# A change to a kernel

A Trainium2 kernel in raw Bass. Each change is traced through the code before it is run; then its result is given, and at the end why.

## The inputs

From the reference program:

~~~python
D_MODEL = 1024
BATCH = 1
SEQ = 256
DEPTH = 4
DEC_BATCH = 8
DEC_SEQ = 8
PAST_LEN = 1024
PAGE_SIZE = 128
N_MIXERS = 3
N_RWKV = (DEPTH + 2) // 3
N_MLA = (DEPTH + 1) // 3
N_MAMBA = DEPTH // 3
RW_HEAD = 64
RW_HEADS = D_MODEL // RW_HEAD
RW_DECAY_LORA = 64
RW_AAA_LORA = 64
RW_MV_LORA = 32
RW_GATE_LORA = 160
RW_LNX_EPS = 64e-5
MLA_HEADS = 16
MLA_Q_LORA = 512
MLA_KV_LORA = 256
MLA_NOPE = 64
MLA_ROPE = 32
MLA_V = 64
MLA_SCALE = 1.0 / math.sqrt(MLA_NOPE + MLA_ROPE)
ROPE_THETA = 10000.0
Q_BLOCK = 128
MB_INNER = 2 * D_MODEL
MB_HEAD = 64
MB_HEADS = MB_INNER // MB_HEAD
MB_GROUPS = 4
MB_STATE = 128
MB_CONV = 4
MB_CONV_DIM = MB_INNER + 2 * MB_GROUPS * MB_STATE
MB_IN_DIM = MB_INNER + MB_CONV_DIM + MB_HEADS
MB_CHUNK = 128
FFN_HIDDEN = 4 * D_MODEL
NORM_EPS = 1e-6
F32 = jnp.float32
kernel_name = 'hybrid_rwkv7_mla_mamba2_decode_step'
~~~

The reference program's inputs, by name, type and shape:

~~~text
x_prompt: float32 [1, 256, 1024]
x_sample: float32 [8, 8, 1024]
cache_mla_ckv: float32 [1, 80, 128, 256]
cache_mla_kpe: float32 [1, 80, 128, 32]
state_rwkv_wkv: float32 [2, 8, 16, 64, 64]
state_rwkv_shift: float32 [2, 8, 1024]
state_ssm: float32 [1, 8, 32, 64, 128]
state_conv: float32 [1, 8, 3, 3072]
page_table: int32 [8, 8]
norm_mix: float32 [4, 1024]
norm_ffn: float32 [4, 1024]
ffn_w1: float32 [4, 1024, 4096]
ffn_w2: float32 [4, 4096, 1024]
rwkv_mu: float32 [2, 6, 1024]
rwkv_w_rkv: float32 [2, 3, 1024, 1024]
rwkv_w0: float32 [2, 1024]
rwkv_w1: float32 [2, 1024, 64]
rwkv_w2: float32 [2, 64, 1024]
rwkv_a0: float32 [2, 1024]
rwkv_a1: float32 [2, 1024, 64]
rwkv_a2: float32 [2, 64, 1024]
rwkv_v0: float32 [1, 1024]
rwkv_v1: float32 [1, 1024, 32]
rwkv_v2: float32 [1, 32, 1024]
rwkv_g1: float32 [2, 1024, 160]
rwkv_g2: float32 [2, 160, 1024]
rwkv_k_k: float32 [2, 1024]
rwkv_k_a: float32 [2, 1024]
rwkv_r_k: float32 [2, 16, 64]
rwkv_lnx_w: float32 [2, 1024]
rwkv_lnx_b: float32 [2, 1024]
rwkv_w_o: float32 [2, 1024, 1024]
mla_w_in: float32 [1, 1024, 800]
mla_q_norm: float32 [1, 512]
mla_kv_norm: float32 [1, 256]
mla_w_uq: float32 [1, 512, 16, 96]
mla_w_uk: float32 [1, 256, 16, 64]
mla_w_uv: float32 [1, 256, 16, 64]
mla_qn_norm: float32 [1, 64]
mla_qr_norm: float32 [1, 32]
mla_kn_norm: float32 [1, 64]
mla_kr_norm: float32 [1, 32]
mla_w_o: float32 [1, 1024, 1024]
mamba_w_in: float32 [1, 1024, 5152]
mamba_conv_w: float32 [1, 4, 3072]
mamba_conv_b: float32 [1, 3072]
mamba_dt_bias: float32 [1, 32]
mamba_a_log: float32 [1, 32]
mamba_d: float32 [1, 32]
mamba_norm: float32 [1, 2048]
mamba_w_o: float32 [1, 2048, 1024]
~~~

## The kernel

This version passes the check below. Parts that the changes do not touch are left out, as marked.

~~~python
from contextlib import ExitStack
import numpy as np
import concourse.bass as bass
from concourse import mybir
from concourse.alu_op_type import AluOpType as ALU
F32 = mybir.dt.float32
F32R = mybir.dt.float32r
I32 = mybir.dt.int32
ACT = mybir.ActivationFunctionType
AX = mybir.AxisListType.X
P = 128
C = 1024
KT = C // P
TP, NB, TS = 256, 8, 8
T = TP + NB * TS
# ... lines 16 to 18 left out
CK = 64
# ... lines 20 to 26 left out
SPLIT = 3
ARENA = 35400
W = KT * T
# ... lines 30 to 90 left out
    add("eps", np.tile(np.float32([EPS, 64e-5, 64 * EPS]), (P, 1)))
# ... lines 92 to 130 left out
    def tick(self, *name, also=()):
        self.n += 1
        self.new[(self.key, name)] = self.n
        for other in also:
            self.new[(self.key, other)] = self.n
        return self.sem, 1
    def at(self, *name):
        if self.old is None:
            return self.sem, 1
        return self.sem, self.old[(self.key, name)]
# ... lines 141 to 146 left out
        self.hidden = sb("residual", [P, KT, T])
        self.normed = sb("normed", [P, KT * T])
        self.v_first = sb("v_first", [P, KT, T])
        self.ring = sb("weight_ring", [P, RING, 16, P])
        self.warm = sb("sqrt_table", [P, 8])
# ... lines 152 to 158 left out
        self.ps = ctx.enter_context(nc.psum_tensor("banks", [P, 8, 512], F32))
# ... lines 160 to 163 left out
    def const(self, name, rows=slice(0, P)):
        c, n = CONST_COLS[name]
        return self.consts[rows, c:c + n]
    def eps(self, i, rows=slice(0, P)):
        return self.const("eps", rows)[:, i:i + 1]
    def param(self, name, i=0, n=1):
        c, _ = PARAM_COLS[name]
        return self.params[:, c + i:c + i + n]
# ... lines 172 to 178 left out
    def at(self, offset, *shape, rows=P):
        n = int(np.prod(shape))
        assert offset + n <= self.arena_size, (offset, shape)
        a = self.arena[0:rows, offset:offset + n]
        if len(shape) == 2:
            a = a.rearrange("p (a b) -> p a b", a=shape[0])
        elif len(shape) == 3:
            a = a.rearrange("p (a b c) -> p a b c", a=shape[0], b=shape[1])
        return a
# ... lines 188 to 199 left out
    def bank(self, i, n=512):
        return self.ps[:, i, 0:n]
    def load_panels(self, sp, reader, first, count, others={}):
# ... lines 203 to 210 left out
            self.nc.tensor.matmul(self.bank(bank), self.const("ident"), self.consts[:, 0:512], start=True, stop=True)
# ... lines 212 to 224 left out
        ins = k.nc.tensor.matmul(out[w * a:w * a + w, :], k.const("ident", slice(base, base + 16))[:, h:h + 1].to_broadcast([16, w]), src,
                                 start=True, stop=True)
# ... lines 227 to 231 left out
        self.k, self.parts, self.act_did, self.pe_did, self.vec_did = k, parts, act_did, pe_did, vec_did
# ... lines 233 to 235 left out
    def hi(self, act, i):
        if i >= len(self.parts):
            return
        if i == 0 or self.parts[i][0] != self.parts[i - 1][0]:
            self.k.wait_panel(act, self.parts[i][0])
        if i >= SPLIT:
            act.wait_ge(*self.pe_did.at("part", i - SPLIT))
        self.k.nc.scalar.activation(self.k.w_hi[:, i % SPLIT], self.raw(i), ACT.Copy).then_inc(*self.act_did.tick("w_hi", i))
    def lo(self, vec, i):
        if i >= len(self.parts):
            return
        vec.wait_ge(*self.act_did.at("w_hi", i))
        last = i + 1 == len(self.parts) or self.parts[i + 1][0] != self.parts[i][0]
        self.k.nc.vector.tensor_tensor(self.k.w_lo[:, i % SPLIT], self.raw(i), self.k.w_hi[:, i % SPLIT].bitcast(F32), ALU.subtract)\
            .then_inc(*self.vec_did.tick("w_lo", i, also=[("panel", self.parts[i][0])] if last else []))
    def ready(self, pe, i):
        pe.wait_ge(*self.vec_did.at("w_lo", i))
    def product(self, out, i, t, x_hi, x_lo, start, stop):
        mm, k = self.k.nc.tensor.matmul, self.k
        hi, lo = k.w_hi[:, i % SPLIT, t, :], k.w_lo[:, i % SPLIT, t, :]
        mm(out, hi, x_hi, start=start, stop=False)
        mm(out, hi, x_lo, start=False, stop=False)
        return mm(out, lo, x_hi, start=False, stop=stop)
def round_act(k, act, act_did, vec_did, src, hi, n, name, step="xh"):
    for i in range(n):
        act.wait_ge(*vec_did.at(name, i))
        k.nc.scalar.activation(hi[:, i, :], src(i), ACT.Copy).then_inc(*act_did.tick(step, i))
def rest_vec(k, vec, act_did, vec_did, src, hi, lo, n, step="xl", of="xh", first=0):
    for i in range(first, n):
        vec.wait_ge(*act_did.at(of, i))
        k.nc.vector.tensor_tensor(lo[:, i, :], src(i), hi[:, i, :].bitcast(F32), ALU.subtract).then_inc(*vec_did.tick(step, i))
class Stats:
    def __init__(self, k, act_did, pe_did, vec_did):
        self.k, self.act_did, self.pe_did, self.vec_did = k, act_did, pe_did, vec_did
    def square(self, act, m):
        act.wait_ge(*self.vec_did.at("res", m))
        self.k.nc.scalar.activation(self.k.normed[:, m * T:(m + 1) * T], self.k.hidden[:, m, :], ACT.Square)\
            .then_inc(*self.act_did.tick("square", m))
# ... lines 274 to 286 left out
    k.nc.scalar.activation(rs, k.bank(7, T), ACT.Sqrt, bias=k.eps(0)).then_inc(*act_did.tick("root"))
# ... lines 288 to 290 left out
    k.nc.scalar.activation(rs, k.bank(7, T), ACT.Sqrt, bias=k.eps(0)).then_inc(*act_did.tick("root"))
# ... lines 292 to 310 left out
        k.nc.vector.tensor_tensor(xl[:, i, :], xt(i), xh[:, i, :].bitcast(F32), ALU.subtract).then_inc(*vec_did.tick("xl", i))
# ... lines 312 to 323 left out
    act_did, = k.tallies("act")
# ... lines 325 to 349 left out
        self.k, self.n0, self.split, self.pool_did = k, n0, split, pool_did
        self.last = l == DEPTH - 1
        self.act_did, self.pe_did, self.vec_did = split.act_did, split.pe_did, split.vec_did
        k.panel += PANELS_FFN
        self.late = Late(k, f"norm_ffn{l}", split.act_did, split.vec_did)
# ... lines 355 to 367 left out
        k, n0, split, late = self.k, self.n0, self.split, self.late
        act_did, pe_did, vec_did = self.act_did, self.pe_did, self.vec_did
# ... lines 370 to 413 left out
    def scalar(self, act, stored=None):
        k, n0, split, act_ring = self.k, self.n0, self.split, self.act_ring
        act_did, pe_did, vec_did = self.act_did, self.pe_did, self.vec_did
# ... lines 417 to 422 left out
        def square(m):
            act.wait_ge(*vec_did.at("fres", m))
            s.activation(k.normed[:, m * T:(m + 1) * T], k.hidden[:, m, :], ACT.Square).then_inc(*act_did.tick("fsquare", m))
# ... lines 426 to 450 left out
        k, n0, split, act_ring = self.k, self.n0, self.split, self.act_ring
        act_did, pe_did, vec_did = self.act_did, self.pe_did, self.vec_did
# ... lines 453 to 476 left out
                v.tensor_tensor(act_ring[:, m % 4, :], k.bank(m % 4, T), self.rs2, ALU.mult).then_inc(*vec_did.tick("scaled", m))
# ... lines 478 to 482 left out
def out_project_pe(k, pe, split, xh, xl, nk, ready, lead=0):
    per = nk // 8
    for m in range(lead):
        split.ready(pe, m)
    for t in range(8 if lead else 0):
        ready(pe, t)
        for m in range(lead):
            ins = split.product(k.bank(m, T), m, t, xh[:, t, :], xl[:, t, :], t == 0, t == 7)
            if t == 7:
                ins.then_inc(*split.pe_did.tick("part", m))
    for i in range(lead, KT * per):
        m, q = i // per, i % per
        split.ready(pe, i)
        if m >= 4 and q == 0:
            pe.wait_ge(*split.vec_did.at("res", m - 4))
        for t in range(8):
            f = 8 * q + t
            if m == 0 and not lead:
                ready(pe, f)
            ins = split.product(k.bank(m % 4, T), i, t, xh[:, f, :], xl[:, f, :], f == 0, f == nk - 1)
        ins.then_inc(*split.pe_did.tick("part", i))
def out_project_act(k, act, split, nk, late):
    per = nk // 8
    stats = Stats(k, split.act_did, split.pe_did, split.vec_did)
    for i in range(KT * per):
        split.hi(act, i + SPLIT)
        if i % per == per - 1 and i >= per:
            stats.square(act, i // per - 1)
            late.hi(act, i // per - 1)
    act.wait_ge(*split.vec_did.at("res", KT - 1))
    late.hi(act, KT - 1)
    stats.square(act, KT - 1)
def out_project_vec(k, vec, split, nk, late):
    per = nk // 8
    for i in range(KT * per):
        split.lo(vec, i + SPLIT)
        if i % per == per - 1:
            m = i // per
            vec.wait_ge(*split.pe_did.at("part", i))
            k.nc.vector.tensor_tensor(k.hidden[:, m, :], k.hidden[:, m, :], k.bank(m % 4, T), ALU.add)\
                .then_inc(*split.vec_did.tick("res", m))
            if m:
                late.lo(vec, m - 1)
    late.lo(vec, KT - 1)
class Late:
    def __init__(self, k, gain, act_did, vec_did):
        self.k, self.gain, self.act_did, self.vec_did = k, gain, act_did, vec_did
        self.xh, self.xl = k.rounded(0, KT, T), k.rounded(W, KT, T)
    def hi(self, act, m):
        self.k.nc.scalar.activation(self.xh[:, m, :], self.k.hidden[:, m, :], ACT.Copy, scale=self.k.param(self.gain, m))\
            .then_inc(*self.act_did.tick("late_hi", m))
    def lo(self, vec, m):
        vec.wait_ge(*self.act_did.at("late_hi", m))
        self.k.nc.vector.scalar_tensor_tensor(self.xl[:, m, :], self.k.hidden[:, m, :], self.k.param(self.gain, m),
                                              self.xh[:, m, :].bitcast(F32), ALU.mult, ALU.subtract)\
            .then_inc(*self.vec_did.tick("late_lo", m))
RW = dict(R=0, K=W, V=2 * W, LW=3 * W, A=4 * W, G=5 * W, DX=6 * W, MA=7 * W, MB=9 * W, LH=11 * W,
          BK=7 * W, AR=9 * W, TMP=11 * W, ZM=6 * W, BON=0, HG=5 * W, HB=5 * W + T, PC=5 * W + 2 * T)
def stage_rwkv_front(k, l, j):
    nc, io = k.nc, k.io
    act_did, pe_did, vec_did = k.tallies("act", "pe", "vec")
    moved = k.sem("shift_moved")
    stored = k.sem("shift_stored")
    res = j > 0
# ... lines 547 to 550 left out
    split = Split(k, [(p0 + n // 2 + (0 if n < 8 else 2 + j), n % 2) for n in range(24)], act_did, pe_did, vec_did)
    R, K, V, A, DX = (k.at(RW[n], KT, T) for n in ("R", "K", "V", "A", "DX"))
    LW, CUM, SG = (k.at(RW[n], KT, T) for n in ("LW", "G", "DX"))
    x = k.normed[:, :].rearrange("p (a b) -> p a b", a=KT)
    P_ = x
    AR, BK = k.at(RW["AR"], KT * NCK, P), k.at(RW["BK"], KT * NCK, P)
# ... lines 557 to 560 left out
    hi = {m: k.rounded(buf[m], KT, T) for m in buf}
    lo = {m: k.rounded(buf[m] + W, KT, T) for m in buf}
    hw, hg, hb = (k.arena[:, RW["LH"] + i * T:RW["LH"] + (i + 1) * T] for i in range(3))
    rs = k.arena[:, RW["DX"]:RW["DX"] + T]
# ... lines 565 to 582 left out
    part = {(what, m): 8 * a + m for a, what in enumerate("KRV") for m in range(KT)}
    mix_of = {"K": 1, "R": 0, "V": 2}
    with nc.Block() as block:
# ... lines 586 to 612 left out
            def rest(p, *tiles):
                for i in tiles or range(KT):
                    vec.wait_ge(*act_did.at("mix_hi", p, i))
                    v.tensor_tensor(lo[p][:, i, :], raw[p][:, i, :], hi[p][:, i, :].bitcast(F32), ALU.subtract)\
                        .then_inc(*vec_did.tick("mix_lo", p, i))
# ... lines 618 to 747 left out
        def _(pe):
# ... lines 749 to 767 left out
            for n, (what, m) in enumerate(plan):
# ... lines 769 to 797 left out
                elif what == "A":
                    ins = mm(out, k.tile(la, 8 + m)[64:128, :], hw[64:128, :], start=True, stop=True)
                    also = [("panel", la)] if m == KT - 1 else []
                elif what == "SG":
                    pe.wait_ge(*act_did.at("tile", tile["hb", 0]))
                    ins = mm(out, k.tile(lv, 8 + m)[32:64, :], hb[32:64, :], start=True, stop=True)
                    also = [("panel", lv)] if m == KT - 1 else []
                else:
# ... lines 806 to 811 left out
                    also = [("part", w)]
# ... lines 813 to 816 left out
        def _(act):
            s = nc.scalar
            s.activation(rs, k.bank(7, T), ACT.Sqrt, bias=k.eps(0)).then_inc(*act_did.tick("root"))
# ... lines 820 to 827 left out
            for n, (what, m) in enumerate(plan):
# ... lines 829 to 845 left out
                elif what in ("LW", "A", "SG"):
                    if what == "SG" and m == 0:
                        act.wait_ge(*vec_did.at("mix", 0, KT - 1))
                    dst, bias = {"LW": (LW, "w0"), "A": (A, "a0"), "SG": (SG, "v0")}[what]
# ... lines 850 to 882 left out
def stage_rwkv_scan(k, j):
    nc, io = k.nc, k.io
    act_did, pe_did, vec_did, pool_did = k.tallies("act", "pe", "vec", "pool")
    state_in = k.sem("state_in")
    stored = k.sem("state_stored")
    V = k.at(RW["V"], KT, T)
    AR = k.at(RW["AR"], KT * NCK, P)
    BK = k.at(RW["BK"], KT * NCK, P)
    Y = k.at(RW["K"], KT, T)
# ... lines 892 to 915 left out
    with nc.Block() as block:
        @block.sync
        def _(sp):
# ... lines 919 to 921 left out
            for i in range(2):
                fs = slice(4 * i * NB, 4 * (i + 1) * NB)
# ... lines 924 to 961 left out
                        ins = nc.tensor.transpose(k.ps[:, 4 * g, (f % 4) * P:(f % 4 + 1) * P], src, k.const("ident"))
# ... lines 963 to 1095 left out
        def _(vec):
# ... lines 1097 to 1103 left out
            for c in range(NCK):
# ... lines 1105 to 1123 left out
                        v.tensor_tensor(TT[g], TT[g], b3(g, 2)[:, 0:4, :], ALU.add).then_inc(*vec_did.tick("T", c, g, lev))
# ... lines 1125 to 1131 left out
                            v.tensor_copy(YM[g], b3(g, 1)[:, 0:4, :]).then_inc(*vec_did.tick("Y", c, g, lev))
# ... lines 1133 to 1147 left out
                for g in range(2):
                    fs = slice(4 * g, 4 * g + 4)
# ... lines 1150 to 1192 left out
def stage_rwkv_output(k, l, j, state_stored):
    nc = k.nc
    act_did, pe_did, vec_did, pool_did = k.tallies("act", "pe", "vec", "pool")
# ... lines 1196 to 1198 left out
    Y, BON, G = (k.at(RW[n], KT, T) for n in ("K", "BON", "V"))
    hg, hb = k.at(RW["HG"], T), k.at(RW["HB"], T)
    flat = lambda a: a.rearrange("p a b -> p (a b)")
    SQ, RS = k.at(RW["AR"], KT, T), k.at(RW["BK"], T, rows=16)
    yh, yl = k.rounded(RW["BK"] + W, KT, T), k.rounded(RW["BK"] + 2 * W, KT, T)
    split = out_split(k, p0, KT, act_did, pe_did, vec_did)
    halves = [(g, slice(4 * g, 4 * g + 4)) for g in range(2)]
    allbanks = k.ps[:, :, 0:T]
    ffn = Ffn(k, l, KT, split, pool_did)
    y_stored = k.sem("y_stored")
    with nc.Block() as block:
# ... lines 1210 to 1252 left out
            nc.scalar.activation(RS, k.bank(0, T)[0:16, :], ACT.Sqrt, bias=k.eps(1, slice(0, 16))).then_inc(*act_did.tick("root"))
# ... lines 1254 to 1257 left out
        def _(vec):
            v = nc.vector
            def gated(i):
                vec.wait_ge(*vec_did.at("b", i))
                vec.wait_ge(*act_did.at("gate", i))
                v.tensor_tensor(Y[:, i, :], Y[:, i, :], G[:, i, :], ALU.mult).then_inc(*vec_did.tick("gated", i))
            def rest(i):
                rest_vec(k, vec, act_did, vec_did, lambda m: Y[:, m, :], yh, yl, i + 1, first=i)
# ... lines 1266 to 1288 left out
HEADS = 16
# ... lines 1290 to 1295 left out
ML_SQ = ML["KN"] + 16 * 640
# ... lines 1297 to 1305 left out
def stage_mla_project(k, l):
    nc, io = k.nc, k.io
    act_did, pe_did, vec_did = k.tallies("act", "pe", "vec")
    landed = k.sem("mla_weights")
    stored = k.sem("mla_stored")
# ... lines 1311 to 1314 left out
    KN, VT = k.at(ML["KN"], KT, TP), k.at(ML["VT"], 2, C)
# ... lines 1316 to 1319 left out
    SQ = k.at(o + 7 * T, KT, T)
# ... lines 1321 to 1325 left out
    xh, xl = k.rounded(o + 15 * T, KT, T), k.rounded(o + 23 * T, KT, T)
# ... lines 1327 to 1333 left out
    split = Split(k, parts, act_did, pe_did, vec_did)
# ... lines 1335 to 1337 left out
    with nc.Block() as block:
# ... lines 1339 to 1350 left out
        def _(pe):
# ... lines 1352 to 1354 left out
            for n, (what, m) in enumerate(kinds):
# ... lines 1356 to 1372 left out
                also = []
                if what in ("qa", "c", "kp"):
# ... lines 1375 to 1379 left out
                    also = [("part", n)]
                elif what in ("qn", "qp"):
                    part = 7 + (n - 7) // 2
# ... lines 1383 to 1385 left out
                    if (n - 7) % 2 == 1:
                        also = [("part", part)]
# ... lines 1388 to 1510 left out
def stage_mla_prompt(k):
    nc, io = k.nc, k.io
    act_did, pe_did, vec_did, pool_did = k.tallies("act", "pe", "vec", "pool")
# ... lines 1514 to 1516 left out
    KN, VT, OT = k.at(ML["KN"], KT, TP), k.at(ML["VT"], 2, C), k.at(ML["OT"], KT, T)
# ... lines 1518 to 1521 left out
    pages, SQ = k.at(ML["KN"], 16, 640), k.at(ML_SQ, C)
# ... lines 1523 to 1529 left out
    with nc.Block() as block:
# ... lines 1531 to 1603 left out
        def _(pool):
# ... lines 1605 to 1607 left out
            for g in range(NG):
                if g >= 2:
                    pool.wait_ge(*pe_did.at("s", g - 2))
                for a in range(4):
                    rows = slice(32 * a, 32 * a + 32)
# ... lines 1613 to 1619 left out
        def _(vec):
            v = nc.vector
            def first(g):
# ... lines 1623 to 1644 left out
            for g in range(NG + 1):
# ... lines 1646 to 1649 left out
                if g == 2:
# ... lines 1651 to 1653 left out
                    for a in range(4):
                        rows = slice(32 * a, 32 * a + 32)
# ... lines 1656 to 1710 left out
def stage_mla_sample(k):
    nc, io = k.nc, k.io
    act_did, pe_did, vec_did, pool_did = k.tallies("act", "pe", "vec", "pool")
    landed = [k.sem("pages_a"), k.sem("pages_b")]
# ... lines 1715 to 1717 left out
    SQ = [k.at(ML_SQ + 1024 * i, HEADS, 64) for i in range(2)]
# ... lines 1719 to 1737 left out
    with nc.Block() as block:
# ... lines 1739 to 1754 left out
        def _(pe):
            mm = nc.tensor.matmul
            def tile(b, kt):
# ... lines 1758 to 1768 left out
                if kt < NPG:
# ... lines 1770 to 1774 left out
                    for half in range(2):
                        out, cols = k.ps[:, 2 * (q % 2) + half, :], slice(half * 512, half * 512 + 512)
                        for rc in range(2):
                            hi, lo = (c[q % 3][:, rc * P:(rc + 1) * P] for c in (ct_hi, ct_lo))
# ... lines 1779 to 1791 left out
                nc.tensor.transpose(k.ps[:, 6, 0:P], mx[:, 0:P], k.const("ident")).then_inc(*pe_did.tick("mt", b))
# ... lines 1793 to 1798 left out
            def spread(b):
                pe.wait_ge(*vec_did.at("diag", b))
                mm(k.ps[:, 6, P:2 * P], k.const("ones"), diag[:, 0:P], start=True, stop=True).then_inc(*pe_did.tick("mb", b))
            def values(b):
# ... lines 1803 to 1806 left out
                for part in range(2):
                    for kt in range(9):
                        rows = slice(0, P if kt < 8 else TS)
# ... lines 1810 to 1833 left out
        def _(act):
# ... lines 1835 to 1846 left out
            def root(q):
                act.wait_ge(*vec_did.at("ss", q))
                s.activation(ss[:, 32 + 16 * (q % 2):48 + 16 * (q % 2)], ss[:, 16 * (q % 2):16 * (q % 2) + 16], ACT.Sqrt,
                             bias=k.eps(2)).then_inc(*act_did.tick("root", q))
            for b in range(NB + 1):
                for kt in range(9):
                    if b < NB and kt < NPG:
# ... lines 1854 to 1861 left out
                        s.activation(SQ[q % 2].rearrange("p a b -> p (a b)"),
                                     k.ps[:, 2 * (q % 2):2 * (q % 2) + 2, :].rearrange("p a b -> p (a b)"), ACT.Square)\
                            .then_inc(*act_did.tick("sq", q))
# ... lines 1865 to 1877 left out
        def _(vec):
            v = nc.vector
            def rest_page(q):
                if q <= last_tile:
                    vec.wait_ge(*act_did.at("ct_hi", q))
                    v.tensor_tensor(ct_lo[q % 3], pages[:, slot(q // NPG, q % NPG), 256:512], ct_hi[q % 3].bitcast(F32),
                                    ALU.subtract).then_inc(*vec_did.tick("ct_lo", q))
            vec.wait_ge(*act_did.at("root_new"))
            v.reciprocal(rk_all, rk_all).then_inc(*vec_did.tick("rk_all"))
            for b in range(NB + 1):
                for kt in range(9):
                    if b < NB:
# ... lines 1890 to 1893 left out
                        if kt < NPG:
                            q = b * NPG + kt
                            s1, rk = ss[:, 16 * (q % 2):16 * (q % 2) + 16], ss[:, 32 + 16 * (q % 2):48 + 16 * (q % 2)]
                            vec.wait_ge(*act_did.at("sq", q))
                            v.tensor_reduce(s1, SQ[q % 2], AX, ALU.add).then_inc(*vec_did.tick("ss", q))
                            vec.wait_ge(*act_did.at("root", q))
                            v.reciprocal(rk, rk).then_inc(*vec_did.tick("rk", q))
# ... lines 1901 to 1930 left out
                    if b and kt == 0:
# ... lines 1932 to 1934 left out
                        v.tensor_scalar(diag[:, 0:P], k.const("ident"), m1[:, 0:1], None, ALU.mult).then_inc(*vec_did.tick("diag", b - 1))
                    if b and kt == 2:
                        vec.wait_ge(*pe_did.at("mb", b - 1))
                        sb = S[(b - 1) % 2]
                        v.tensor_tensor(sb, sb, bcm(k.ps[:, 6, P:2 * P], 9), ALU.subtract).then_inc(*vec_did.tick("sub", b - 1))
# ... lines 1940 to 1942 left out
                    if b and kt == 5:
                        vec.wait_ge(*pe_did.at("pv", b - 1))
                        v.reciprocal(rden[:, 0:P], k.ps[:, 7, 256:384]).then_inc(*vec_did.tick("rd", b - 1))
# ... lines 1946 to 1951 left out
def stage_mla_output(k, l):
    nc = k.nc
    act_did, pe_did, vec_did, pool_did = k.tallies("act", "pe", "vec", "pool")
# ... lines 1955 to 1958 left out
    split = out_split(k, p0, KT, act_did, pe_did, vec_did)
    ffn = Ffn(k, l, KT, split, pool_did)
    with nc.Block() as block:
# ... lines 1962 to 1965 left out
        def _(pe):
# ... lines 1967 to 1972 left out
            out_project_pe(k, pe, split, oh, ol, KT, lambda e, i: e.wait_ge(*vec_did.at("xl", i)))
# ... lines 1974 to 1978 left out
        def _(act):
# ... lines 1980 to 1984 left out
            for i in range(KT):
                nc.scalar.activation(oh[:, i, :], OT[:, i, :], ACT.Copy).then_inc(*act_did.tick("xh", i))
# ... lines 1987 to 1998 left out
MH = 32
MT = 16
MB, _o = {}, 0
for _n, _s in (("XBC", 24 * T), ("ZS", MT * T), ("Y", MT * T), ("AC", T), ("DT", T), ("EA", T), ("TE", T), ("TM", 9 * MH),
               ("EE", 10 * MH), ("REST", 0)):
    MB[_n] = _o
    _o += _s
def stage_mamba_project(k, l):
    nc, io = k.nc, k.io
    act_did, pe_did, vec_did, pool_did = k.tallies("act", "pe", "vec", "pool")
    landed = k.sem("conv_in")
    stored = k.sem("conv_stored")
    p0 = k.panel
    k.panel += 21
    XBC, ZS, DT = k.at(MB["XBC"], 24, T), k.at(MB["ZS"], MT, T), k.at(MB["DT"], T)
    o = MB["REST"]
    NS = 3
# ... lines 2016 to 2018 left out
    acc = [k.at(o + T * i, T) for i in range(NS)]
# ... lines 2020 to 2024 left out
    SQ = k.at(o, KT * T)
    o += KT * T
    rs = k.at(o, T)
# ... lines 2028 to 2032 left out
    xh, xl = k.rounded(MB["Y"], KT, T), k.rounded(MB["Y"] + W, KT, T)
    split = Split(k, [(p0 + n // 2, n % 2) for n in range(ntile)], act_did, pe_did, vec_did)
    xt = lambda i: x[:, i * T:(i + 1) * T]
    with nc.Block() as block:
        @block.sync
        def _(sp):
            sp.dma_start(cin.rearrange("p a b -> p (a b)"), io["conv_in"]).then_inc(landed, 16)
            k.load_panels(sp, vec_did, p0, 21 - RING)
        @block.tensor
        def _(pe):
            for n in range(ntile):
# ... lines 2044 to 2046 left out
                for i in range(KT):
                    if n == 0:
                        pe.wait_ge(*vec_did.at("xl", i))
                    ins = split.product(k.bank(n % 4, T), n, i, xh[:, i, :], xl[:, i, :], i == 0, i == KT - 1)
                ins.then_inc(*pe_did.tick("part", n))
        @block.scalar
        def _(act):
            s = nc.scalar
            entry_act(k, act, act_did, vec_did, rs, split, xt, xh)
            for n in range(ntile):
                act.wait_ge(*pe_did.at("part", n))
                b = k.bank(n % 4, T)
                if n < 16:
                    s.activation(ZS[:, n, :], b, ACT.Silu).then_inc(*act_did.tick("t", n))
# ... lines 2061 to 2070 left out
                else:
                    s.activation(DT, b, ACT.Identity, bias=k.param("dt_bias")).then_inc(*act_did.tick("t", n))
                if n >= 17:
                    i = n - 17
                    act.wait_ge(*vec_did.at("conv", i))
                    s.activation(XBC[:, i, :], acc[i % NS], ACT.Silu, bias=k.param("conv_b", i)).then_inc(*act_did.tick("xbc", i))
                split.hi(act, n + SPLIT)
        @block.gpsimd
        def _(pool):
# ... lines 2080 to 2087 left out
            nc.gpsimd.dma_start(io["conv_out"], cout.rearrange("p a b -> p (a b)")).then_inc(stored, 16)
            pool.wait_ge(stored, 16)
        @block.vector
        def _(vec):
# ... lines 2092 to 2095 left out
            vec.wait_ge(landed, 16)
            vec.wait_ge(*pool_did.at("zero", NS - 1))
            for i in range(24):
# ... lines 2099 to 2103 left out
                for j in range(3):
# ... lines 2105 to 2108 left out
                    v.scalar_tensor_tensor(accs(i), raws(i)[:, :, j:j + TS], w, accs(i), ALU.mult, ALU.add)\
                        .then_inc(*vec_did.tick("tap", i, j, also=[("conv", i)] if j == 2 else []))
# ... lines 2111 to 2116 left out
def stage_mamba_decay(k):
    nc = k.nc
    act_did, pe_did, vec_did = k.tallies("act", "pe", "vec")
    AC4, DT4 = k.at(MB["AC"], T), k.at(MB["DT"], T)
    AC, DT, TE = (k.at(MB[n], T, rows=MH) for n in ("AC", "DT", "TE"))
    TM, TN = k.at(MB["TM"], 3, 3 * MH), k.at(MB["DT"], 3 * MH)
    state_in = [k.sem(f"ssm_in{i}") for i in range(5)]
# ... lines 2124 to 2133 left out
    with nc.Block() as block:
        @block.sync
        def _(sp):
            for i, buffer in enumerate(ssm_buffers(k)):
                sp.dma_start(buffer, k.io["ssm"][i]).then_inc(state_in[i], 16)
        @block.scalar
        def _(act):
# ... lines 2141 to 2144 left out
            s.activation(t2, t1, ACT.Exp, scale=-1.0).then_inc(*act_did.tick("e"))
            act.wait_ge(*act_did.at("e"))
            s.activation(t1, t2, ACT.Ln, bias=1.0).then_inc(*act_did.tick("ln"))
# ... lines 2148 to 2159 left out
        def _(vec):
# ... lines 2161 to 2163 left out
                ins = v.tensor_copy(pick[r, :], k.const("ident", r)[:, r])
# ... lines 2165 to 2175 left out
            v.tensor_copy(ends[:, 2:10], AC[:, TP + TS - 1::TS]).then_inc(*vec_did.tick("ends"))
            vec.wait_ge(*vec_did.at("ends"))
            v.tensor_tensor(dg, bcm(k.const("ident", slice(0, MH))[:, 0:MH], 10), bc(ends, MH), ALU.mult).then_inc(*vec_did.tick("dg"))
            v.tensor_tensor(TE[:, 0:TP].rearrange("p (a b) -> p a b", a=2), bc(ends[:, 0:2], P),
                            AC[:, 0:TP].rearrange("p (a b) -> p a b", a=2), ALU.subtract)
            v.tensor_tensor(TE[:, TP:T].rearrange("p (a b) -> p a b", a=NB), bc(ends[:, 2:10], TS),
                            AC[:, TP:T].rearrange("p (a b) -> p a b", a=NB), ALU.subtract).then_inc(*vec_did.tick("te"))
# ... lines 2183 to 2233 left out
def ssm_buffers(k):
    arena = [k.at(MB["REST"] + 6144 + 2048 * i, 2048) for i in range(2)]
    return arena + [k.ring[:, (k.panel + 2 + i) % RING, :, :].rearrange("p a b -> p (a b)") for i in range(RING)]
def stage_mamba_scan(k, state_in):
    nc, io = k.nc, k.io
    act_did, pe_did, vec_did, pool_did = k.tallies("act", "pe", "vec", "pool")
    state_out = [k.sem(f"ssm_out{i}") for i in range(5)]
    prompt_out = k.sem("ssm_prompt_out")
    flat = lambda a: a.rearrange("p a b -> p (a b)")
    XBC, Y = k.at(MB["XBC"], 24, T), k.at(MB["Y"], MT, T)
    ACS, pick = k.rounded(MB_ACS, T), k.rounded(MB_PICK, MH)
    eye_r, mask_p, mask_s = k.rounded(MB["AC"], P), k.rounded(MB["AC"] + P, P), k.rounded(MB["AC"] + 2 * P, 64)
    TM, TN, EE = k.at(MB["TM"], 9, MH), k.at(MB["DT"], 3 * MH), k.at(MB["EE"], 10, MH)
    TMS = [flat(TM)[:, 96 * i + 64:96 * i + 80] for i in range(3)]
    o = MB["REST"]
    XDT, XDW, HT = (k.at(o + 2048 * i, MH, 64) for i in range(3))
    HB = ssm_buffers(k)
    SEG = [k.at(o + 10240 + 512 * i, 512) for i in range(4)]
    CB = [k.at(o + 12288, 4, P), k.at(MB["EA"], 4, P)]
# ... lines 2253 to 2255 left out
    YI = k.normed[:, 0:1024].rearrange("p (a b) -> p a b", a=MT)
    BM = [k.normed[:, 1024 + 256 * p:1280 + 256 * p].rearrange("p (a b) -> p a b", a=2) for p in range(4)]
    YTK = [k.normed[:, 2048:2560], k.at(MB_CM, 512)]
# ... lines 2259 to 2263 left out
    unit_no = {u: n for n, u in enumerate(u for it in range(SCAN_ITERS) for u in scan_units(it))}
    plan = list(unit_no)
    bank_of = lambda u: 4 + unit_no[u] % 3
    copied = lambda u: u[0] in ("BT2", "BT", "CB2", "CB") or u[:2] == ("H", 0)
    with nc.Block() as block:
        @block.sync
        def _(sp):
            def stored(b):
                sp.wait_ge(state_out[b % 5], 16 * (b // 5 + 1))
            for b in range(NB):
                sp.wait_ge(*vec_did.at("unit", ("S", b, 1, 1)))
                sp.dma_start(io["ssm_sample"][b], HB[b % 5]).then_inc(state_out[b % 5], 16)
                if 1 <= b < 4:
                    stored(b - 1)
                    sp.dma_start(HB[b - 1], io["ssm"][b + 4]).then_inc(state_in[b - 1], 16)
                if b == 5:
                    stored(3)
                    k.load_panels(sp, None, k.panel, 1 - RING)
                    stored(4)
                    k.load_panels(sp, None, k.panel, 2 - RING)
            for g in range(4):
                sp.wait_ge(*vec_did.at("unit", ("H", 1, g)))
# ... lines 2286 to 2294 stand in the diff
            ident = k.const("ident")
            def seg(n):
                c, q = step(n)
                if n >= 2:
                    pe.wait_ge(*act_did.at("e", n - 2))
                pe.wait_ge(*vec_did.at("mask"))
                out = k.bank(2 + n % 2)
                if c == 2:
                    mm(out[:, 0:256], eye_r, mask_s.unsqueeze(1).to_broadcast([P, 4, 64]), start=True, stop=True)
                    for i in range(4):
                        for h in range(2):
                            head = 16 * (q // 2) + 8 * h + 4 * (q % 2) + i
                            ins = mm(out[half[h], 64 * i:64 * i + 64], pick[0:64, head:head + 1].bitcast(F32).to_broadcast([64, 64]),
                                     ACS[0:64, smp].bitcast(F32), start=False, stop=True, skip_group_check=True)
                else:
                    mm(out, eye_r, mask_p.unsqueeze(1).to_broadcast([P, 4, P]), start=True, stop=True)
                    rows = half[n % 2]
                    for i in range(4):
                        head = 4 * q + i
                        ins = mm(out[:, i * P:i * P + P], pick[rows, head:head + 1].to_broadcast([64, P]), ACS[rows, tokens(c)],
                                 start=False, stop=True, skip_group_check=True)
                ins.then_inc(*pe_did.tick("seg", n))
            def outputs(n):
# ... lines 2318 to 2327 left out
                else:
                    pe.wait_ge(*vec_did.at("unit", ("XT", c, q // 2)))
                    if c:
                        pe.wait_ge(*act_did.at("unit", ("H", 0, q // 2)))
                        for i in range(2):
                            f = 2 * q + i
                            mm(k.ps[:, n % 2, 256 + i * P:256 + i * P + P], flat(HT)[:, f * P:(f + 1) * P], XBC[:, 20 + q // 2, tokens(c)],
# ... lines 2335 to 2340 left out
            def unit(u):
                n, out = unit_no[u], k.bank(bank_of(u))
                if n >= 3:
                    pe.wait_ge(*(act_did if copied(plan[n - 3]) else vec_did).at("unit", plan[n - 3]))
                if u[0] == "XT2":
                    for a in range(4):
                        for h in range(2):
                            ins = mm(out[half[h], a * P:a * P + P], XBC[:, 8 * u[1] + 4 * h + a, smp], ident, start=True, stop=True)
# ... lines 2349 to 2375 left out
                else:
                    _, b, a, h = u
                    rows = slice(64 * h + 32 * (b // 4), 64 * h + 32 * (b // 4) + 32)
# ... lines 2379 to 2382 left out
            def read(b):
                pe.wait_ge(state_in[b % 5], 16 * (b // 5 + 1))
# ... lines 2385 to 2438 left out
        def _(pool):
# ... lines 2440 to 2447 left out
            for it in range(SCAN_ITERS):
# ... lines 2449 to 2470 left out
                if 3 <= it < 19:
                    b, i = divmod(it - 3, 2)
                    pool.wait_ge(*pe_did.at("read", b))
                    part = HB[b % 5][:, 1024 * i:1024 * i + 1024].rearrange("p (h d) -> p h d", d=64)
                    g_.tensor_tensor(part, part, bc(EE[:, 2 + b, 16 * i:16 * i + 16], 64), ALU.mult).then_inc(*pool_did.tick("hb", b, i))
        @block.vector
        def _(vec):
# ... lines 2478 to 2481 left out
            def outputs(n):
# ... lines 2483 to 2499 left out
                for i in range(2):
                    f = 2 * q + i
                    ins = v.scalar_tensor_tensor(Y[:, f, tok], XBC[:, f, tok], k.param("d_skip", f), k.ps[:, n % 2, i * P:i * P + P],
                                                 ALU.mult, ALU.add)
                if c:
                    ins.then_inc(*vec_did.tick("yd", n))
                    vec.wait_ge(*vec_did.at("yd", n))
                    ins = v.tensor_tensor(Y[:, two, tok], Y[:, two, tok], YT, ALU.add)
                ins.then_inc(*vec_did.tick("y", n))
            def unit(u):
                src = k.bank(bank_of(u))
# ... lines 2511 to 2522 left out
                elif u[0] == "H":
# ... lines 2524 to 2529 left out
                    part = flat(HT)[:, 512 * g:512 * g + 512]
                    ins = v.tensor_tensor(part, part, src, ALU.add)
                elif u[0] == "YT":
                    tok = slice(TP + 32 * u[1], TP + 32 * u[1] + 32)
                    vec.wait_ge(*pe_did.at("unit", u))
                    for g in range(4):
                        fs = slice(4 * g, 4 * g + 4)
                        ins = v.tensor_tensor(Y[:, fs, tok], Y[:, fs, tok], src.rearrange("p (a g t) -> p a g t", a=4, g=4)[:, :, g, :], ALU.mult)
                else:
                    _, b, a, h = u
                    part = HB[b % 5][:, 1024 * a + 512 * h:1024 * a + 512 * h + 512]
                    vec.wait_ge(*pool_did.at("hb", b, a))
                    vec.wait_ge(*pe_did.at("unit", u))
                    ins = v.tensor_tensor(part, part, src, ALU.add)
                ins.then_inc(*vec_did.tick("unit", u))
            for it in range(SCAN_ITERS):
                if it >= 3:
                    outputs(it - 3)
                for u in scan_units(it):
                    if not copied(u):
                        unit(u)
                if it == 0:
                    vec.wait_ge(*act_did.at("unit", ("BT2",)))
                    for p in range(4):
# ... lines 2554 to 2570 stand in the diff
            k.load_panels(sp, vec_did, p0, 8 + PANELS_FFN)
# ... lines 2572 to 2619 stand in the diff
    "shift": (2, P, KT * NB), "wkv": (2, P, KT * NB * CK), "w_uk": (P, 2048), "w_ukT": (P, 2048), "w_uv": (P, 2048),
    "pages": (POOL, P, 640), "conv_in": (P, 576), "ssm": (NB, P, 2048), "page_table": (1, NB * NPG),
}
OUTPUTS = {
    "y": (P, KT * T), "ckv": (P, 2 * T), "kpe": (32, T), "shift_out": (2, P, KT * 9), "wkv_prompt": (2, P, 512),
    "wkv_sample": (2, P, KT * NB * CK), "conv_out": (P, 648), "ssm_prompt": (P, 2048), "ssm_sample": (NB, P, 2048),
}
def build(nc, old):
# ... lines 2628 to 2632 left out
    with ExitStack() as ctx:
        k = Kit(nc, ctx, io, old)
        stage_load(k)
        for l in range(DEPTH):
            if l % 3 == 0:
                stage_rwkv_front(k, l, l // 3)
                state_stored = stage_rwkv_scan(k, l // 3)
                stage_rwkv_output(k, l, l // 3, state_stored)
            elif l % 3 == 1:
                stage_mla_project(k, l)
                stage_mla_prompt(k)
                stage_mla_sample(k)
                stage_mla_output(k, l)
# ... lines 2646 to 2653 stand in the diff
    kk, m = -(-w.shape[0] // P) * P, -(-w.shape[1] // P) * P
    full = np.zeros((kk, m), np.float32)
    full[:w.shape[0], :w.shape[1]] = w
    return full.reshape(kk // P, P, m // P, P).transpose(0, 2, 1, 3)
def pack_panels(d):
    out = []
    def panel(tiles):
        tiles = list(tiles) + [np.zeros((P, P), np.float32)] * (16 - len(tiles))
# ... lines 2662 to 2738 left out
def kernel(**inputs):
# ... lines 2740 to 2749 left out
    rows = lambda w: w.reshape(2, P, C).transpose(1, 0, 2).reshape(P, 2 * C)
# ... lines 2751 to 2783 left out
~~~

## The check

Each version is built for the chip and then run in the instruction-level simulator with its race detector on. The run must end, and the outputs must be finite and agree with the reference within bounds. A version can fail by a data race, a semaphore race, a deadlock, NaN or inf, wrong values, a read of memory that it has not written, or a refusal by the build. The simulator fills memory that was never written with NaN and refuses most reads of bytes that still belong to an earlier tile.

## Change 1, to the kernel above

~~~diff
--- before.py
+++ after.py
@@ -2286,9 +2286,6 @@
                 sp.dma_start(io["ssm_prompt"][:, 512 * g:512 * g + 512], flat(HT)[:, 512 * g:512 * g + 512]).then_inc(prompt_out, 16)
             stored(7)
             k.load_panels(sp, None, k.panel, 0)
-            stored(5)
-            stored(6)
-            sp.wait_ge(prompt_out, 64)
         @block.tensor
         def _(pe):
             mm = nc.tensor.matmul
@@ -2554,17 +2551,25 @@
                         v.tensor_scalar(flat(BM[p]), BT2, k.const("seq4")[:, p:p + 1], None, ALU.mult).then_inc(*vec_did.tick("bm", p))
             vec.wait_ge(*vec_did.at("unit", ("YT", 1)))
             v.tensor_tensor(Y[:, :, smp], Y[:, :, smp], YI, ALU.add).then_inc(*vec_did.tick("yfin"))
-def stage_mamba_output(k, l):
+    return [(state_out[0], 32), (state_out[1], 32), (prompt_out, 64)]
+def stage_mamba_output(k, l, states_stored):
     nc = k.nc
     act_did, pe_did, vec_did, pool_did = k.tallies("act", "pe", "vec", "pool")
     p0 = k.panel
     k.panel += 8
     ZS, Y = k.at(MB["ZS"], MT, T), k.at(MB["Y"], MT, T)
-    SQ, RS = k.at(MB["XBC"], MT, T), k.at(MB["REST"], 4, T)
+    SQ, RS = k.at(MB["XBC"], MT, T), k.at(MB["REST"], T)
+    RSB = k.at(MB["XBC"] + MT * T, 4, T)
+    part_sum = [k.at(MB["AC"] + T * i, T) for i in range(4)]
     yh = k.rounded(MB["REST"] + 4 * T, MT, T)
     yl = k.rounded(MB["ZS"], MT, T)
     split = out_split(k, p0, MT, act_did, pe_did, vec_did)
     ffn = Ffn(k, l, 2 * KT, split, pool_did)
+    opened = [(0, 0), (1, 0), (0, 1), (1, 1), (0, 2), (0, 3)]
+    order = opened + [(1, 2), (1, 3)] + [(m, g) for m in range(2, KT) for g in range(4)]
+    number = {mg: n for n, mg in enumerate(order)}
+    bank_of = lambda n: n if n < 7 else 3 + (n - 7) % 4
+    by_pool = (1, 3)
     with nc.Block() as block:
         @block.sync
         def _(sp):
@@ -2572,48 +2577,128 @@
         @block.vector
         def _(vec):
             v = nc.vector
-            for g in range(4):
+            def gated(g):
                 fs = slice(4 * g, 4 * g + 4)
                 v.tensor_tensor(Y[:, fs, :], Y[:, fs, :], ZS[:, fs, :], ALU.mult).then_inc(*vec_did.tick("z", g))
-            for i in range(SPLIT):
+            def rest(g):
+                for f in range(4 * g, 4 * g + 4):
+                    vec.wait_ge(*act_did.at("xh", f))
+                    v.scalar_tensor_tensor(yl[:, f, :], Y[:, f, :], k.param("m_norm", f), yh[:, f, :].bitcast(F32), ALU.mult, ALU.subtract)\
+                        .then_inc(*vec_did.tick("xl", f))
+            def scaled(n):
+                m, g = order[n]
+                vec.wait_ge(*pe_did.at("acc", n))
+                if n >= 4:
+                    vec.wait_ge(*pool_did.at("added", n - 4))
+                v.tensor_tensor(part_sum[n % 4], k.bank(bank_of(n), T), RSB[:, g, :], ALU.mult)\
+                    .then_inc(*vec_did.tick("scaled", n, also=[("res", m)] if g == 3 else []))
+            gated(0)
+            split.lo(vec, 0)
+            gated(2)
+            rest(0)
+            split.lo(vec, 2)
+            rest(1)
+            split.lo(vec, 1)
+            rest(2)
+            rest(3)
+            vec.wait_ge(*act_did.at("root"))
+            v.reciprocal(RS, RS).then_inc(*vec_did.tick("rs"))
+            vec.wait_ge(*act_did.at("rsb", 3))
+            for i in range(3, 2 * KT + 3):
                 split.lo(vec, i)
-            for g in range(4):
-                vec.wait_ge(*act_did.at("root", g))
-                v.reciprocal(RS[:, g, :], RS[:, g, :]).then_inc(*vec_did.tick("rs", g))
-                vec.wait_ge(*vec_did.at("rs", g))
-                for f in range(4 * g, 4 * g + 4):
-                    v.scalar_tensor_tensor(Y[:, f, :], Y[:, f, :], k.param("m_norm", f), RS[:, g, :], ALU.mult, ALU.mult)\
-                        .then_inc(*vec_did.tick("n", f))
-                if g:
-                    rest_vec(k, vec, act_did, vec_did, lambda i: Y[:, i, :], yh, yl, 4 * g, first=4 * g - 4)
-            rest_vec(k, vec, act_did, vec_did, lambda i: Y[:, i, :], yh, yl, MT, first=MT - 4)
-            out_project_vec(k, vec, split, MT, ffn.late)
+                scaled(2 * i - 6)
+                scaled(2 * i - 5)
+                if i >= 6 and i % 2 == 0:
+                    ffn.late.lo(vec, i // 2 - 3)
+            ffn.late.lo(vec, KT - 1)
             ffn.vector(vec)
         @block.gpsimd
         def _(pool):
+            for g in by_pool:
+                fs = slice(4 * g, 4 * g + 4)
+                nc.gpsimd.tensor_tensor(Y[:, fs, :], Y[:, fs, :], ZS[:, fs, :], ALU.mult).then_inc(*pool_did.tick("z", g))
+            for n, (m, g) in enumerate(order):
+                pool.wait_ge(*vec_did.at("scaled", n))
+                if g:
+                    pool.wait_ge(*pool_did.at("added", number[m, g - 1]))
+                nc.gpsimd.tensor_tensor(k.hidden[:, m, :], k.hidden[:, m, :], part_sum[n % 4], ALU.add)\
+                    .then_inc(*pool_did.tick("added", n, also=[("res", m)] if g == 3 else []))
             ffn.gpsimd(pool)
         @block.scalar
         def _(act):
+            s = nc.scalar
+            s.activation(k.warm[:, 0:1], k.eps(0), ACT.Sqrt)
+            for landed, count in states_stored:
+                act.wait_ge(landed, count)
+            split.hi(act, 0)
+            def halves(g):
+                act.wait_ge(*(pool_did if g in by_pool else vec_did).at("z", g))
+                for f in range(4 * g, 4 * g + 4):
+                    s.activation(yh[:, f, :], Y[:, f, :], ACT.Copy, scale=k.param("m_norm", f)).then_inc(*act_did.tick("xh", f))
+                fs = slice(4 * g, 4 * g + 4)
+                s.activation(SQ[:, fs, :], Y[:, fs, :], ACT.Square).then_inc(*act_did.tick("sq", g))
+            halves(0)
+            split.hi(act, 2)
+            halves(1)
+            split.hi(act, 1)
+            halves(2)
+            halves(3)
+            act.wait_ge(*pe_did.at("mean"))
+            s.activation(RS, k.bank(7, T), ACT.Sqrt, bias=k.eps(0)).then_inc(*act_did.tick("root"))
             for g in range(4):
-                fs = slice(4 * g, 4 * g + 4)
-                act.wait_ge(*vec_did.at("z", g))
-                nc.scalar.activation(SQ[:, fs, :], Y[:, fs, :], ACT.Square).then_inc(*act_did.tick("sq", g))
-            for i in range(SPLIT):
+                act.wait_ge(*pe_did.at("spread", g))
+                s.activation(RSB[:, g, :], k.bank(6 + g % 2, T), ACT.Copy).then_inc(*act_did.tick("rsb", g))
+            def square(m):
+                s.activation(k.normed[:, m * T:(m + 1) * T], k.hidden[:, m, :], ACT.Square).then_inc(*act_did.tick("square", m))
+            for i in range(3, 2 * KT + 3):
                 split.hi(act, i)
-            for g in range(4):
-                act.wait_ge(*pe_did.at("mean", g))
-                nc.scalar.activation(RS[:, g, :], k.bank(4 + g, T), ACT.Sqrt, bias=k.eps(0)).then_inc(*act_did.tick("root", g))
-            round_act(k, act, act_did, vec_did, lambda i: Y[:, i, :], yh, MT, "n")
-            out_project_act(k, act, split, MT, ffn.late)
+                m = i // 2 - 3
+                if i >= 6 and i % 2 == 0:
+                    act.wait_ge(*pool_did.at("res", m))
+                    ffn.late.hi(act, m)
+                    square(m)
+            act.wait_ge(*pool_did.at("res", KT - 1))
+            ffn.late.hi(act, KT - 1)
+            square(KT - 1)
             ffn.scalar(act)
         @block.tensor
         def _(pe):
+            mm = nc.tensor.matmul
+            def group(n):
+                m, g = order[n]
+                i = 2 * m + g // 2
+                split.ready(pe, i)
+                if n >= 7:
+                    pe.wait_ge(*vec_did.at("scaled", n - 4))
+                for t in range(4):
+                    f = 4 * g + t
+                    if n < 6:
+                        pe.wait_ge(*vec_did.at("xl", f))
+                    ins = split.product(k.bank(bank_of(n), T), i, f % 8, yh[:, f, :], yl[:, f, :], t == 0, t == 3)
+                ins.then_inc(*pe_did.tick("acc", n, also=[("part", i)] if g % 2 else []))
+            def means(pair):
+                for g in pair:
+                    pe.wait_ge(*act_did.at("sq", g))
+                for i in range(4):
+                    for g in pair:
+                        ins = mm(k.ps[32 * g:32 * g + 32, 7, 0:T], k.const("mean512")[:, 0:32], SQ[:, 4 * g + i, :], start=i == 0, stop=i == 3)
+                return ins
+            for n in range(4):
+                group(n)
+            means((0, 1))
+            group(4)
+            means((2, 3)).then_inc(*pe_did.tick("mean"))
+            group(5)
+            pe.wait_ge(*vec_did.at("rs"))
             for g in range(4):
-                pe.wait_ge(*act_did.at("sq", g))
-                for i in range(4):
-                    ins = nc.tensor.matmul(k.bank(4 + g, T), k.const("mean512"), SQ[:, 4 * g + i, :], start=i == 0, stop=i == 3)
-                ins.then_inc(*pe_did.tick("mean", g))
-            out_project_pe(k, pe, split, yh, yl, MT, lambda e, i: e.wait_ge(*vec_did.at("xl", i)))
+                if g >= 2:
+                    pe.wait_ge(*act_did.at("rsb", g - 2))
+                rows = slice(32 * g, 32 * g + 32)
+                mm(k.bank(6 + g % 2, T), k.const("ident", rows)[:, 32 * g:32 * g + 1].to_broadcast([32, P]), RS[rows, :],
+                   start=True, stop=True).then_inc(*pe_did.tick("spread", g))
+            pe.wait_ge(*act_did.at("rsb", 2))
+            for n in range(6, len(order)):
+                group(n)
             ffn.tensor(pe)
 INPUTS = {
     "x": (P, KT * T), "consts": CONSTS.shape, "params": (P, NPARAM), "panels": (PANELS, P, 16 * P),
@@ -2646,8 +2731,8 @@
             else:
                 stage_mamba_project(k, l)
                 state_in = stage_mamba_decay(k)
-                stage_mamba_scan(k, state_in)
-                stage_mamba_output(k, l)
+                states_stored = stage_mamba_scan(k, state_in)
+                stage_mamba_output(k, l, states_stored)
         assert k.panel == PANELS, (k.panel, PANELS)
     return k.new
 def to_tiles(w):
~~~

### Trace

**Step 1. The diff, hunk by hunk.**
- Scan, sync engine: drops `stored(5)`, `stored(6)` and `sp.wait_ge(prompt_out, 64)`.
- Scan, end: returns `(state_out[0], 32)`, `(state_out[1], 32)`, `(prompt_out, 64)`; `build` passes them on.
- Output stage, layout: `RS` shrinks to one T; new `RSB` in XBC, `part_sum` on AC/DT/EA/TE; `order`, `number`, `bank_of`, `by_pool`.
- Vector: gating split with Pool, `yl` made before normalising, and `scaled(n)` multiplies a bank by `RSB`, ticking `"scaled"` and `"res"`.
- Pool: gates groups 1 and 3, then adds `part_sum` into `hidden`, ticking `"added"` and `"res"`.
- Scalar: waits for the stores, makes `yh` and `SQ`, root, four spreads, then late halves.
- Tensor: 32 groups of four tiles on banks 0 to 6, means in bank 7, spreads in banks 6 and 7.

**Step 2. The removed store waits.** T = 320, so XBC is 0..7680, ZS 7680..12800, Y 12800..17920, AC 17920 and REST 19808. `HT` is 23904..25952, `HB[0]` 25952..28000 and `HB[1]` 28000..30048. `yh` is 21088..26208, so it overlaps bytes that DMAs may still be reading. Does anything write there first? `split.hi(act, 0)` writes only `w_hi`, and it follows the loop `act.wait_ge(landed, count)`. Stores b = 0 and 5 give `state_out[0]` 32, b = 1 and 6 give `state_out[1]` 32, and four prompt stores give 64. `HB[2]` is still covered by `stored(7)`. That loop orders `yh` after the stores.

**Step 3. Arena overlaps in the output stage.** `yl` lies on ZS. `rest(1)` writes `yl` 4..7 after `xh`, and `halves(1)` waits for Pool's `z` 1, which read those ZS bytes. `SQ` is 0..5120, and late `xh`/`xl` reuse it; Scalar has passed `pe_did.at("mean")` by then, and Vector's late part follows `late_hi`. `RSB` is 5120..6400 and does not touch late's 0..5120. `part_sum` is 17920..19200, which ends at TM. Where FFN places its buffers is left out.

**Step 4. Operands.** Pool reads only SBUF (`Y`, `ZS`, `hidden`, `part_sum`), so no PSUM operand reaches it. `scaled` has one PSUM and one SBUF input. The means write 32 partitions at 32g in bank 7, one quadrant per group; the Trainium skill's PSUM page says groups in different quadrants of one bank are independent, so interleaving the pair keeps both sums. The spread reads 32 rows of `RS` starting at 32g and selects column 32g of the identity, so it broadcasts row 32g.

**Step 5. PSUM reuse.** n = 0..6 use banks 0..6; n = 7 uses 3, 8 uses 4, 9 uses 5, 10 uses 6, 11 uses 3. The intended wait `vec_did.at("scaled", n - 4)` names the previous user: 7 to 3, 10 to 6, 31 to 27. Bank 7 is read by the root before `rs`, which PE waits for before spreading. Spread 2 waits `rsb` 0, spread 3 waits `rsb` 1, and group 6 waits `rsb` 2. The banks are protected, provided each name resolves to the intended tick.

**Step 6. Intended progress.** Part 0 ends at n = 2, part 2 at n = 3, part 1 at n = 5, part 3 at n = 7. Scalar's `hi(3)`, `hi(4)`, `hi(5)` wait parts 0, 1, 2, all before the spreads. For i = 6, `hi(6)` waits part 3, group 7, which needs `scaled(3)`, issued by Vector at i = 4. For a middle trip i = 10, part 7 is n = 15, needing `scaled(11)` from i = 8. At i = 18, part 15 is n = 31, needing `scaled(27)` from i = 16. By intent there is no cycle.

**Step 7. What do the waits resolve to?** `tick` does `self.new[(self.key, name)] = self.n`, and `at` returns `self.old[(self.key, name)]` when a recorded build exists. One key holds one value; a second tick with the same name replaces the first, and nothing in `tick` refuses it. So every new name must be unique within its tally.

The new line ticks `vec_did.tick("scaled", n, ...)` for n = 0..31. The output stage hands this `vec_did` to `out_split`, and Ffn takes `self.vec_did = ... split.vec_did`. Ffn's vector method already holds `v.tensor_tensor(act_ring[:, m % 4, :], k.bank(m % 4, T), self.rs2, ALU.mult).then_inc(*vec_did.tick("scaled", m))`. That is the same tally and the same name, with integer m. Ffn elsewhere uses `"fres"` and `"fsquare"` beside `"res"` and `"square"`, which shows that the namespace is shared.

**Step 8. Does the collision cover small indices?** The bounds of Ffn's loop are left out, but `m % 4` with a 4-slot ring is a loop over hidden tiles; FFN_HIDDEN / 128 is 32 of them. An overlap at only some of 0..31 would be enough. `ffn.vector(vec)` runs after all of the new ticks, so Ffn's counts are the ones that remain.

**Step 9. Run with the replaced values.** Pool's first add has `pool.wait_ge(*vec_did.at("scaled", 0))`, now the count of Ffn's `scaled` 0, far beyond the 32 output products. Vector at i = 5 issues `scaled(4)`, which has `vec.wait_ge(*pool_did.at("added", 0))`. Pool's add 0 waits for an Ffn instruction that stands later in Vector's own queue. Vector cannot get there. In parallel, PE's group 7 waits `at("scaled", 3)`, also an Ffn count, and Ffn's first product stands behind group 7 on PE. Scalar then stops at `hi(6)` for part 3, which group 7 would tick. All four engines stand still.

**Step 10. Other new names.** `"res"` on Vector comes only from `scaled` here, and on Pool from `added`; Ffn uses `"fres"`. The `"xl"`, `"xh"`, `"sq"` and `"root"` names are not printed in Ffn with the same indices. Whether Pool's `"added"` recurs in Ffn is left out.

**Step 11. Weighing.** The stores, overlaps and bank order close. The reused `"scaled"` name makes early waits point at later ticks and forms the Vector/Pool cycle on every schedule. Waits that are too late cause no race before the stop, so a hang is expected first. The doubt left is only the unseen bounds of Ffn's loop.

Verdict before the run: it deadlocks (chance of passing: 6 in 100).

### Result

The version deadlocked.

~~~text
DeadlockException: Deadlock detected!
simulate(): machine quiescent with 36 timeline(s) still parked — deadlock:
  core 0 I-18654: parked on SemWait { wait: SyncWait { sync_type: semaphore, id: 171, ant_name: Some("vec40"), wait_mode: sem_ge_imm, wait_value: Some(36), wait_reg: None }, receive_overhead_ns: 0 }
  core 0 I-18788: parked on SemWait { wait: SyncWait { sync_type: semaphore, id: 172, ant_name: Some("pool40"), wait_mode: sem_ge_imm, wait_value: Some(3), wait_reg: None }, receive_overhead_ns: 7 }
  core 0 I-19204: parked on SemWait { wait: SyncWait { sync_type: semaphore, id: 171, ant_name: Some("vec40"), wait_mode: sem_ge_imm, wait_value: Some(184), wait_reg: None }, receive_overhead_ns: 35 }
  core 0 I-19381: parked on SemWait { wait: SyncWait { sync_type: semaphore, id: 170, ant_name: Some("pe40"), wait_mode: sem_ge_imm, wait_value: Some(13), wait_reg: None }, receive_overhead_ns: 8 }
[cut]
~~~

## Trying a fix

Steps 7 to 9 found it. By counting, `pool40` 3 is `added` 0, awaited by Vector, and `pe40` 13 is part 3, awaited by Scalar. `vec40` 184 is likely Pool's wait, taken from Ffn's `"scaled"`. The output stage needs its own name; the list is cut.

~~~diff
--- before.py
+++ after.py
@@ -2592,5 +2592,5 @@
                     vec.wait_ge(*pool_did.at("added", n - 4))
                 v.tensor_tensor(part_sum[n % 4], k.bank(bank_of(n), T), RSB[:, g, :], ALU.mult)\
-                    .then_inc(*vec_did.tick("scaled", n, also=[("res", m)] if g == 3 else []))
+                    .then_inc(*vec_did.tick("out_scaled", n, also=[("res", m)] if g == 3 else []))
             gated(0)
             split.lo(vec, 0)
@@ -2619,5 +2619,5 @@
                 nc.gpsimd.tensor_tensor(Y[:, fs, :], Y[:, fs, :], ZS[:, fs, :], ALU.mult).then_inc(*pool_did.tick("z", g))
             for n, (m, g) in enumerate(order):
-                pool.wait_ge(*vec_did.at("scaled", n))
+                pool.wait_ge(*vec_did.at("out_scaled", n))
                 if g:
                     pool.wait_ge(*pool_did.at("added", number[m, g - 1]))
@@ -2670,5 +2670,5 @@
                 split.ready(pe, i)
                 if n >= 7:
-                    pe.wait_ge(*vec_did.at("scaled", n - 4))
+                    pe.wait_ge(*vec_did.at("out_scaled", n - 4))
                 for t in range(4):
                     f = 4 * g + t
~~~

The tick and both of its waits take a name that no printed line uses, so `scaled` 0 should resolve to 24 and group 7 can follow `scaled` 3. The reached waits indicate that `rs`, `root`, `acc` 0 to 4 and `added` 0 resolve properly. What remains is Ffn's left-out reuse of the banks and of the arena, which the hang could have hidden; that risk is moderate. Chance of passing: 85 in 100.

The patched version passed the check.

The run confirms the rename; the patched version was not run on a chip. The patch cures the fault: each wait now takes this stage's own count, and no overlap or part of the change is given up. The three hunks were tested only together. The reading of 184 and the forecast's worry about the banks and the arena rested on left-out lines of Ffn; in the simulator that worry did not come true.

## Why change 1 failed

The rule comes from the code of `tick` and `at`: one tally keeps one count per name, and the last tick under a name is the one that all its waits resolve to. Before the change the output stage ticked no `"scaled"`, so Ffn's use of it stood alone. A chip would hang too (not run): the semaphore waits cannot be met, which the Trainium skill's page on debugging hangs lists as a cause.

The trace in hindsight. The forecast was right, by the true cause. Steps 7 and 9 decided it. Step 8 guessed Ffn's loop from left-out lines; the message bears out that a low index was overwritten, though not the full bounds. PE's own wait is not in the printed message, so group 7 standing on `scaled` 3 is likely. Step 10's doubts about `"added"`, `"xl"` and the others are settled in the simulator by the patched version, which keeps those names. The bank order and overlaps of steps 2 to 6 also stand there unchanged.

To carry over. When a change adds a tick name to a tally that another helper also ticks, search that helper for the same name and indices, because the later tick silently replaces the count that earlier waits resolve to.
